# A change to a kernel

A Trainium2 kernel in raw Bass for eight cores. Each change is traced through the code before it is run; then its result is given, and at the end why.

## The inputs

From the reference program:

~~~python
D_MODEL = 1024
BATCH = 2
SEQ = 8192
DEPTH = 1
GRID_W = 64
CTX_LEN = 256
HEAD_DIM = 64
N_Q_HEADS = 8
N_KV_HEADS = 2
GQA_GROUP = N_Q_HEADS // N_KV_HEADS
WINDOW = 128
BLOCK = 128
ROPE_BASE = 10000.0
ROPE_PAIRS = HEAD_DIM // 4
N_GMLP_GROUPS = 8
GMLP_GROUP_DIM = 64
GMLP_WIDTH = N_GMLP_GROUPS * GMLP_GROUP_DIM
CHUNK = 128
FFN_HIDDEN = ((8 * D_MODEL // 3 + 255) // 256) * 256
Q_W = N_Q_HEADS * HEAD_DIM
KV_W = N_KV_HEADS * HEAD_DIM
IN_SPLITS = (Q_W, Q_W + KV_W, Q_W + 2 * KV_W, Q_W + 2 * KV_W + GMLP_WIDTH,
             Q_W + 2 * KV_W + 2 * GMLP_WIDTH, Q_W + 2 * KV_W + 2 * GMLP_WIDTH + D_MODEL)
IN_W = Q_W + 2 * KV_W + 2 * GMLP_WIDTH + 2 * D_MODEL
LN_EPS = 1e-5
NEG_INF = -1e30
DEEPNORM_ALPHA = (2 * DEPTH) ** 0.25
DEEPNORM_BETA = (8 * DEPTH) ** -0.25
kernel_name = 'hybrid_window_gqa_gmlp_dit_block'
def setup_inputs(seed: int = 0) -> dict:
    key = jax.random.key(seed)
    ks = jax.random.split(key, 21)
    f32 = jnp.float32
    def nrm(k, shape, s):
        return jax.random.normal(k, shape, f32) * s
    return {
        'x': nrm(ks[0], (BATCH, SEQ, D_MODEL), 1.0),
        'c': nrm(ks[1], (BATCH, D_MODEL), 1.0),
        'ctx': nrm(ks[2], (BATCH, CTX_LEN, D_MODEL), 1.0),
        'c_ctx': nrm(ks[3], (D_MODEL,), 1.0),
        'w_ada': nrm(ks[4], (DEPTH, D_MODEL, 6 * D_MODEL), 0.5 * D_MODEL ** -0.5),
        'b_ada': nrm(ks[5], (DEPTH, 6 * D_MODEL), 0.02),
        'w_in': nrm(ks[6], (DEPTH, D_MODEL, IN_W), D_MODEL ** -0.5),
        'attn_sink': nrm(ks[7], (DEPTH, N_Q_HEADS), 0.5),
        'gmlp_ln_g': 1.0 + nrm(ks[8], (DEPTH, GMLP_WIDTH), 0.02),
        'gmlp_ln_b': nrm(ks[9], (DEPTH, GMLP_WIDTH), 0.02),
        'w_spatial': nrm(ks[10], (DEPTH, N_GMLP_GROUPS, CHUNK, CHUNK), CHUNK ** -0.5),
        'b_spatial': 1.0 + nrm(ks[11], (DEPTH, N_GMLP_GROUPS, CHUNK), 0.02),
        'w_branch_a': nrm(ks[12], (DEPTH, Q_W, D_MODEL), Q_W ** -0.5),
        'w_branch_b': nrm(ks[13], (DEPTH, GMLP_WIDTH, D_MODEL), GMLP_WIDTH ** -0.5),
        'w_out': nrm(ks[14], (DEPTH, D_MODEL, D_MODEL), DEEPNORM_BETA * D_MODEL ** -0.5),
        'ln1_g': 1.0 + nrm(ks[15], (DEPTH, D_MODEL), 0.02),
        'ln1_b': nrm(ks[16], (DEPTH, D_MODEL), 0.02),
        'w_ffn_in': nrm(ks[17], (DEPTH, D_MODEL, 2 * FFN_HIDDEN), D_MODEL ** -0.5),
        'w_ffn_out': nrm(ks[18], (DEPTH, FFN_HIDDEN, D_MODEL), DEEPNORM_BETA * FFN_HIDDEN ** -0.5),
        'ln2_g': 1.0 + nrm(ks[19], (DEPTH, D_MODEL), 0.02),
        'ln2_b': nrm(ks[20], (DEPTH, D_MODEL), 0.02),
    }
~~~

## The kernel

This version passes the check below. Parts that the changes do not touch are left out, as marked.

~~~python
import numpy as np
from contextlib import ExitStack
import concourse.bass as bass
import concourse.mybir as mybir
from concourse.bass_utils import run_bass_kernel_spmd
F32 = mybir.dt.float32
BF16 = mybir.dt.bfloat16
AF = mybir.ActivationFunctionType
ALU = mybir.AluOpType
NCORES = 8
D = 1024
T = 2048
NT = 16
TH = 2304
NTH = 18
CTX = 256
# ... lines 17 to 27 left out
class Op:
    __slots__ = ('id', 'eng', 'fn', 'deps', 'dur', 'lat', 'prio', 'dma', 'bytes', 'succ', 'npred', 'ready', 'pos',
                 'need', 'vc', 'vdma', 'sem', 'semval', 'tick', 'est', 'last')
class Rec:
    def __init__(self):
        self.calls = []
    def __getattr__(self, name):
        def f(*a, **kw):
            self.calls.append((name, a, kw))
            return self
        return f
# ... lines 39 to 45 stand in the diff
        self.ops = []
        self.cells = {}
    @staticmethod
    def is_ap(x):
        return hasattr(x, 'ap') and hasattr(x, 'offset') and hasattr(x, 'tensor')
    def cells_of(self, ap):
# ... lines 52 to 55 left out
        if name not in ('arena', 'psum'):
            n = 1 + sum(s * (k - 1) for s, k in dims)
            return [(name, i) for i in range(off // (128 * D), (off + n - 1) // (128 * D) + 1)]
# ... lines 59 to 76 left out
    def free(ap):
        n = 1
        for s, k in list(ap.ap)[1:]:
            n *= int(k)
        return n
    def cost(self, eng, name, a, kw, out, ins):
# ... lines 83 to 92 left out
            return 0.2 + max(n, self.free(ins[0])) / 985.0
        if eng == 'dve':
            if name == 'bn_stats':
                return 0.155 + self.free(ins[0]) / 960.0
# ... lines 97 to 103 stand in the diff
                return 0.1 + n / 1200.0
            if name == 'tensor_tensor':
                if kw.get('op') == ALU.pow:
                    return 0.56
# ... lines 108 to 111 left out
    def packets(eng, src, dst):
        total = 1
        for _, k in dst.ap:
            total *= int(k)
        run = 1
        for st, k in reversed([(int(a), int(b)) for a, b in dst.ap][1:]):
# ... lines 118 to 120 left out
        esz = 4 if (src if eng == 'pool' else dst).dtype == F32 else 2
# ... lines 122 to 126 left out
    def op(self, eng, fn, dur=None, prio=None, after=(), order=()):
# ... lines 128 to 130 left out
        o.id = len(self.ops)
# ... lines 132 to 138 left out
        for name, a, kw in rec.calls:
# ... lines 140 to 155 left out
        o.dur = total if dur is None else dur
# ... lines 157 to 199 left out
    def schedule(self):
# ... lines 201 to 213 left out
        order = {e: [] for e in self.ENG}
# ... lines 215 to 300 left out
        self.order = order
        self.est = max(free.values())
    def emit(self, nc, es):
        self.schedule()
        ops, order = self.ops, self.order
# ... lines 306 to 323 left out
        for o in seq:
# ... lines 325 to 342 left out
            if o.dma:
                bits[o.id] = ndma
                for k, last in enumerate(sem_last):
# ... lines 346 to 350 left out
                else:
                    o.sem = len(sem_last)
                    o.semval = 16
                    sem_last.append(o)
# ... lines 355 to 387 left out
def build_nc(debug_stop=None):
    nc = bass.Bass("TRN2", target_bir_lowering=False)
    es = ExitStack()
    G = Graph()
    def din(name, shape):
        return nc.dram_tensor(name, list(shape), F32, kind="ExternalInput").ap()
    xh = din("xh", [TH, D])
    ctxb = din("ctxb", [CTX, D])
    cvec_d = din("cvec", [128, 16])
    wada_d = din("wada", [24, 128, 8 * 256])
    badac_d = din("badac", [128, 128])
    badabc_d = din("badabc", [128, 2048])
    wqk_d = din("wqk", [5, 128, 8 * 128])
    wu_d = din("wu", [4, 128, 8 * 128])
    wv_d = din("wv", [128, 8 * 128])
    wvb_d = din("wvb", [128, 8 * 512])
    wc1_d = din("wc1", [8, 128, 24 * 128])
    wout_d = din("wout", [128, 8 * 1024])
    wst_d = din("wst", [128, 8 * 128])
    bsbc_d = din("bsbc", [128, 512])
    wff1_d = din("wff1", [NR, 128, 8 * 512])
    wff2_d = din("wff2", [NR, 128, FG * 1024])
    ropec_d = din("ropec", [128, TH])
    ropes_d = din("ropes", [128, TH])
    masks_d = din("masks", [128, 4 * 128])
    ident_d = din("ident", [128, 128])
    perm_d = din("perm", [128, 128])
    esink_d = din("esink", [128, 8])
    glgc_d = din("glgc", [128, 8])
# ... lines 417 to 421 left out
    arena = es.enter_context(nc.sbuf_tensor("arena", [128, ARENA_BYTES // 2], BF16))
    psum = es.enter_context(nc.psum_tensor("psum", [128, 4096], F32))
    def at(kib, dtype, *shape):
        off = int(kib * KB)
        esz = 4 if dtype == F32 else 2
        n = int(np.prod(shape))
        assert off % 32 == 0 and off + n * esz <= ARENA_BYTES, (off, n * esz)
        a = arena[:, off // 2: off // 2 + n * esz // 2]
        if dtype == F32:
            a = a.bitcast(F32)
        if len(shape) == 2:
            a = a.rearrange('p (a b) -> p a b', a=shape[0])
        elif len(shape) == 3:
            a = a.rearrange('p (a b c) -> p a b c', a=shape[0], b=shape[1])
        elif len(shape) == 4:
            a = a.rearrange('p (a b c d) -> p a b c d', a=shape[0], b=shape[1], c=shape[2])
        return a
    def bk(i, n=1):
        return psum[:, i * 512:(i + n) * 512]
    def bkb(i):
        return psum[:, i * 512:(i + 1) * 512].bitcast(BF16)
    def flat(a):
        return a.rearrange('p a b -> p (a b)') if len(a.shape) == 3 else a
    cst = [0]
    def const(dtype, *shape):
        esz = 4 if dtype == F32 else 2
        off = cst[0]
        cst[0] += (int(np.prod(shape)) * esz + 31) // 32 * 32
        return at(off / KB, dtype, *shape)
    ident = const(BF16, 128)
    perm = const(BF16, 128)
    masks = const(BF16, 4, 128)
    esink = const(F32, 8)
# ... lines 455 to 458 left out
    sc = const(BF16, 16)
    glgc = const(F32, 8)
    bias2 = const(F32, 4, 128)
    g2bc = const(F32, 1024)
    neghalf = const(F32, 8)
    NST = 12
    stt = const(F32, NST, 16)
    mvr = const(F32, NST, 8)
# ... lines 467 to 473 stand in the diff
    merged = [at(94, BF16, 8, 8, 128), at(126, BF16, 8, 8, 128)]
    kT = at(120, BF16, TH)
    kcT = at(124.5, BF16, CTX)
    vaug = at(125, BF16, NTH, 2, 66)
    vcaug = at(129.75, BF16, 2, 2, 66)
    vnp = [at(102, BF16, 8, 512), at(131, BF16, 8, 512)]
# ... lines 480 to 489 stand in the diff
    wu = at(154, BF16, 4, 8, 128)
    wvb = at(162, BF16, 8, 512)
    hcT = at(170, BF16, 8, CTX)
    ropec = at(174, F32, TH)
    ropes = at(183, F32, TH)
    qraw = [at(192 + i, BF16, 512) for i in range(2)]
# ... lines 496 to 502 stand in the diff
    yatm = [at(168 + i, BF16, 512) for i in range(2)]
    wc1 = [at(x, BF16, 24, 128) for x in (154, 160, 142, 182, 188)]
    th = [at(150, F32, 2, 512), at(174, F32, 2, 512), at(178, F32, 2, 512)]
    woutb = at(182, BF16, 8, 1024)
    wstage = at(198, F32, 1024)
    xr2 = [at(46, F32, D), at(62, F32, D)]
    ln1g = at(50, F32, D)
    ln1b = at(66, F32, D)
    xnb2 = [at(166 + 2 * i, BF16, D) for i in range(2)]
    w1 = [at(198, BF16, 8, 512), at(142, BF16, 8, 512), at(158, BF16, 8, 512)]
    w2 = [at(x, BF16, FG, 1024) for x in (54, 58, 70, 74, 46)]
    w2st = [at(170, F32, 512), at(180, F32, 512)]
    sgb = [at(172 + 2 * i, F32, 512) for i in range(2)]
    actb = [at(x, BF16, FG, 1024) for x in (176, 150, 154, 50, 62, 66)]
    y0 = [at(182 + 4 * i, F32, D) for i in range(2)]
# ... lines 518 to 527 stand in the diff
            def f(e, i0=i0):
                for i in range(i0, min(i0 + part, n)):
                    r = e.matmul(out, lhsT=pairs[i][0], rhs=pairs[i][1], start=(i == 0), stop=(i == n - 1))
                return r
            o = G.op('pe', f)
        return o
    st_i = [0]
    def stats(src, n, both=False):
        s = st_i[0] % NST
        st_i[0] += 1
        st, mv = stt[:, s], mvr[:, s]
        for i in range(n // 512):
            G.op('dve', lambda e, i=i: e.bn_stats(out=st[:, 6 * i:6 * i + 6], in_=src[:, 512 * i:512 * i + 512]))
        G.op('dve', lambda e: e.bn_aggr(out=mv[:, 0:2], in_=st[:, 0:6 * (n // 512)]))
        G.op('dve', lambda e: e.tensor_scalar(out=mv[:, 2:3], in0=mv[:, 1:2], scalar1=EPS, scalar2=None, op0=ALU.add))
        G.op('dve', lambda e: e.tensor_scalar(out=mv[:, 5:6], in0=mv[:, 0:1], scalar1=-1.0, scalar2=None, op0=ALU.mult))
        G.op('pool', lambda e: e.tensor_tensor(out=mv[:, 3:4], in0=mv[:, 2:3], in1=neghalf[:, 0:1], op=ALU.pow))
        if both:
            G.op('pool', lambda e: e.tensor_scalar(out=mv[:, 4:5], in0=mv[:, 5:6], scalar1=mv[:, 3:4], scalar2=1.0,
                                                   op0=ALU.mult, op1=ALU.mult))
            return mv[:, 3:4], mv[:, 4:5]
        return mv[:, 3:4], mv[:, 5:6]
    class Banks:
        def __init__(self, *b):
            self.b, self.i = b, 0
        def __call__(self):
            self.i += 1
            return self.b[(self.i - 1) % len(self.b)]
    def col_block(h, w, bank):
        kind, q = {0: 0, 1: 1, 3: 2, 4: 3}[h // 4], h % 4
        pm = bk(bank)[:, 0:4]
        def f(e):
            for s in range(2):
                for k in range(8):
                    r = e.matmul(pm[:, 2 * s:2 * s + 2], lhsT=w[:, k, s * 128:(s + 1) * 128], rhs=sc[:, k:16:8],
                                 start=(k == 0), stop=(k == 7))
            return r
        G.op('pe', f, dur=16 * 0.055)
        dst, ba = modc[:, kind, q, 0:4], badac[:, kind, q, 0:4]
        if kind in (1, 3):
            G.op('dve', lambda e: e.scalar_tensor_tensor(out=dst, in0=pm, scalar=1.0, in1=ba, op0=ALU.add, op1=ALU.add))
        else:
            G.op('dve', lambda e: e.tensor_tensor(out=dst, in0=pm, in1=ba, op=ALU.add))
    def bc_block(h, w, bank):
        which, q = (0, h - 8) if h < 12 else (1, h - 20)
        gi = which * 4 + q
        pb = bk(bank)[:, 0:256]
        bsl = bslice[h % 2]
        load(bsl, badabc_d[:, gi * 256:(gi + 1) * 256])
        mm(pb, [(scb[:, k, :], w[:, k, :]) for k in range(8)])
        dst = (g2bc if which else g1bc)[:, q * 256:(q + 1) * 256]
        G.op('dve', lambda e: e.tensor_tensor(out=dst, in0=pb, in1=bsl, op=ALU.add))
        if which == 0:
            G.op('dve', lambda e: e.tensor_scalar(out=dst, in0=dst, scalar1=0.5, scalar2=None, op0=ALU.mult))
    def mcol(kind, chunk, which):
# ... lines 583 to 610 stand in the diff
                    out=dst, in_=pt, func=AF.Identity, scale=sc_, bias=sh_))
            else:
                G.op('dve', lambda e, pt=pt, dst=dst, sc_=sc_, sh_=sh_: e.tensor_scalar(
                    out=dst, in0=pt, scalar1=sc_, scalar2=sh_, op0=ALU.mult, op1=ALU.add))
    qk_i = [0]
    def qk_unit(m, hcol, n, dst, banks, pbanks):
        pq, ps = bk(banks())[:, 0:n], bk(pbanks())[:, 0:n]
        r = qk_i[0] % 2
        qk_i[0] += 1
        mm(pq, [(wqk[:, m, k, :], hT[:, k, hcol:hcol + n]) for k in range(8)])
        qr = qraw[r][:, 0:n]
        a, b_ = rt[r][:, 0, 0:n], rt[r][:, 1, 0:n]
        G.op('act', lambda e: e.activation(out=qr, in_=pq, func=AF.Copy))
        G.op('pe', lambda e: e.matmul(ps, lhsT=perm, rhs=qr, start=True, stop=True))
        G.op('dve', lambda e: e.tensor_tensor(out=a, in0=pq, in1=ropec[:, hcol:hcol + n], op=ALU.mult))
        G.op('dve', lambda e: e.tensor_tensor(out=b_, in0=ps, in1=ropes[:, hcol:hcol + n], op=ALU.mult))
        G.op('pool', lambda e: e.tensor_tensor(out=dst, in0=a, in1=b_, op=ALU.add))
    def k_unit(g, banks, pbanks=None):
# ... lines 629 to 635 stand in the diff
        dst = (vaug if kind == 'x' else vcaug)[:, ti, :, 0:64]
        pv = bk(banks())[:, 0:128]
        mm(pv, [(src[:, k, ti * 128:(ti + 1) * 128], wv[:, k, :]) for k in range(8)], 8)
        G.op('act', lambda e: e.activation(out=dst, in_=pv.rearrange('p (a b) -> p a b', a=2), func=AF.Copy))
    def kc_unit(banks):
        pq = bk(banks())[:, 0:CTX]
        mm(pq, [(wqk[:, 4, k, :], hcT[:, k, :]) for k in range(8)])
        G.op('act', lambda e: e.activation(out=kcT, in_=pq, func=AF.Copy))
# ... lines 644 to 667 stand in the diff
            ks = srcs[s][0]
            def f(e, b0=b0, ks=ks):
                for kv in range(2):
                    i = e.matmul(bk(b0 + kv), lhsT=ks[kv * 64:(kv + 1) * 64, :], rhs=qT[kv * 64:(kv + 1) * 64, g, :, tt],
                                 start=True, stop=True)
                return i
            G.op('pe', f, dur=0.23)
            G.op('act', lambda e, s=s, b0=b0: e.activation(out=flat(P[:, s]), in_=bk(b0, 2), func=AF.Exp, scale=0.125),
                 after=gelus[-1:])
            if s in (0, 2):
                mi = (0 if j == 0 else 1) if s == 0 else (3 if j == NT - 1 else 2)
                G.op('dve', lambda e, s=s, mi=mi: e.tensor_tensor(
                    out=P[:, s], in0=P[:, s], in1=masks[:, mi:mi + 1, :].to_broadcast([128, 8, 128]), op=ALU.mult))
        pf = bk(bk_misc())
        def f(e):
            for c in range(4):
                for gi in range(2):
                    i = e.matmul(pf[gi * 64:(gi + 1) * 64, c * 128:(c + 1) * 128],
                                 lhsT=vn(j)[:, (2 * c + gi) * 64:(2 * c + gi + 1) * 64], rhs=wst[:, 2 * c + gi, :],
                                 start=True, stop=True)
            return i
        G.op('pe', f, dur=0.25)
        sb = sbt[j % 2]
        for c in range(4):
            G.op('dve', lambda e, c=c: e.scalar_tensor_tensor(
                out=sb[:, c * 128:(c + 1) * 128], in0=pf[:, c * 128:(c + 1) * 128], scalar=glgc[:, c:c + 1],
                in1=bias2[:, c, :], op0=ALU.mult, op1=ALU.add))
        G.op('dve', lambda e: e.tensor_tensor(out=ybT[:, g, :, tt], in0=sb.rearrange('p (a b) -> p a b', a=4),
                                              in1=guT[:, g, :, tt], op=ALU.mult))
        ya = yatm[j % 2]
        ob = bk(4).rearrange('p (g d) -> p g d', g=4)
        for kv in range(2):
            def f(e, kv=kv):
                for h in range(4):
                    for s in range(5):
                        i = e.matmul(ob[:, h, 0:65], lhsT=P[:, s, kv * 4 + h, :], rhs=srcs[s][1][:, kv, 0:65],
                                     start=(s == 0), stop=(s == 4))
                return i
            G.op('pe', f, dur=20 * 0.038)
            dn = dens[:, j % 2, kv]
            G.op('dve', lambda e, kv=kv, dn=dn: e.tensor_tensor(out=dn[:, 0:4], in0=ob[:, :, 64], in1=esk[:, 4 * kv:4 * kv + 4],
                                                                op=ALU.add))
            G.op('dve', lambda e, dn=dn: e.reciprocal(out=dn[:, 4:8], in_=dn[:, 0:4]))
            G.op('dve', lambda e, kv=kv, dn=dn: e.tensor_tensor(
                out=ya[:, kv * 256:(kv + 1) * 256].rearrange('p (g d) -> p g d', g=4), in0=ob[:, :, 0:64],
                in1=dn[:, 4:8].unsqueeze(2).to_broadcast([128, 4, 64]), op=ALU.mult))
        pt = bkb(bk_misc())
        def f(e):
            for c in range(4):
                i = e.transpose(pt[:, c * 128:(c + 1) * 128], ya[:, c * 128:(c + 1) * 128], ident)
            return i
        G.op('pe', f, dur=0.25)
        G.op('dve', lambda e: e.tensor_copy(out=yaT[:, g, :, tt], in_=pt[:, 0:512].rearrange('p (a b) -> p a b', a=4)))
# ... lines 721 to 723 left out
    def c1_load(i):
        cast_load(flat(c1_slot(i)), wc1_d[i % 8])
    def c1_unit(i, g, banks):
        w = c1_slot(i)
# ... lines 728 to 734 stand in the diff
            G.op('act', lambda e, x=x, pg=pg: e.activation(out=t2[:, x], in_=pg, func=AF.Tanh, scale=0.5))
        for x, y in enumerate((yaT, ybT)):
            pa = bk(banks())
            mm(pa, [(w[:, 4 * x + k, :], y[:, g, k, :]) for k in range(4)])
            G.op('dve', lambda e, x=x, pa=pa: e.scalar_tensor_tensor(out=t2[:, x], in0=t2[:, x], scalar=1.0, in1=pa,
                                                                     op0=ALU.add, op1=ALU.mult))
        dst = merged[g // 2][:, 4 * (g % 2):4 * (g % 2) + 4, m, :]
        G.op('pool', lambda e: e.tensor_tensor(
            out=dst, in0=t2[:, 0].rearrange('p (a b) -> p a b', a=4),
            in1=t2[:, 1].rearrange('p (a b) -> p a b', a=4), op=ALU.add))
    def wout_step(k):
        load(wstage, wout_d[:, k * 1024:(k + 1) * 1024])
# ... lines 747 to 753 stand in the diff
            hs = slice(half * 512, (half + 1) * 512)
            mm(pm, [(merged[t // 8][:, t % 8, k, :], woutb[:, k, hs]) for k in range(8)])
            G.op('dve', lambda e, pm=pm, hs=hs: e.scalar_tensor_tensor(out=w[:, hs], in0=x[:, hs], scalar=ALPHA, in1=pm,
                                                                       op0=ALU.mult, op1=ALU.add))
        rstd, nmr = stats(w, 1024, True)
        G.op('act', lambda e: e.activation(out=w, in_=w, func=AF.Identity, scale=rstd, bias=nmr))
        G.op('pool', lambda e: e.tensor_tensor(out=w, in0=w, in1=ln1g, op=ALU.mult))
        G.op('pool', lambda e: e.tensor_tensor(out=w, in0=w, in1=ln1b, op=ALU.add))
        rstd2, nmr2 = stats(w, 1024, True)
# ... lines 763 to 766 left out
        for h in range(2):
            def f(e, h=h):
                pt = bkb(tb[h]).rearrange('p (c t q) -> p c t q', c=4, t=2)
                for c in range(4):
                    r = e.transpose(pt[:, c, p], xn[:, (4 * h + c) * 128:(4 * h + c + 1) * 128], ident)
                return r
            G.op('pe', f, dur=4 * 0.058)
        if p:
            for c in range(8):
                pt = bkb(tb[c // 4])[:, (c % 4) * 256:(c % 4 + 1) * 256]
                G.op('act', lambda e, c=c, pt=pt: e.activation(
                    out=h2T[:, c, (t - 1) * 128:(t + 1) * 128], in_=pt, func=AF.Identity,
                    scale=mcol(3, c, 0), bias=mcol(2, c, 0)))
    def load_w1(i):
        cast_load(flat(w1[i % 3]), wff1_d[i % NR])
    w2st_i = [0]
    def load_w2(i):
        for q in range(2 * FG):
            stg = w2st[w2st_i[0] % 2]
            w2st_i[0] += 1
            fi, hs = q // 2, slice((q % 2) * 512, (q % 2 + 1) * 512)
# ... lines 788 to 818 left out
    G.finals = []
    held = []
    def tail(t, b0):
# ... lines 822 to 825 left out
        st, mv = stt[:, s], mvr[:, s]
# ... lines 827 to 829 left out
        if t == NT - 1:
# ... lines 831 to 836 left out
            for h in range(2):
                G.op('dve', lambda e, h=h: e.scalar_tensor_tensor(
                    out=bk(b0 + h), in0=bk(b0 + h), scalar=mv[:, 0:1], in1=ln2g[:, half(h)], op0=ALU.subtract,
                    op1=ALU.mult))
            held[0]()
            for h in range(2):
                G.op('dve', lambda e, h=h: e.scalar_tensor_tensor(
                    out=acc[:, half(h)], in0=bk(b0 + h), scalar=rs, in1=ln2b[:, half(h)], op0=ALU.mult,
                    op1=ALU.add))
                G.finals.append(load(out_d[t * 128:(t + 1) * 128, half(h)], acc[:, half(h)]))
            return
        for h in range(2):
            G.op('dve', lambda e, h=h: e.scalar_tensor_tensor(
                out=bk(b0 + h), in0=bk(b0 + h), scalar=1.0, in1=acc[:, half(h)], op0=ALU.mult, op1=ALU.add,
                accum_out=st[:, h:h + 1]))
        G.op('dve', lambda e: e.tensor_scalar(out=mv[:, 0:1], in0=st[:, 0:1], scalar1=st[:, 1:2], scalar2=-1.0 / D,
                                              op0=ALU.add, op1=ALU.mult))
        G.op('act', lambda e: e.activation(out=junk, in_=bk(b0, 2), func=AF.Square, bias=mv[:, 0:1], scale=1.0,
                                           accum_out=st[:, 8:9]))
        yy = bk(b0, 2) if t == NT - 2 else y
        G.op('dve', lambda e: e.scalar_tensor_tensor(out=yy, in0=bk(b0, 2), scalar=mv[:, 0:1], in1=ln2g, op0=ALU.add,
                                                     op1=ALU.mult))
        G.op('dve', lambda e: e.tensor_scalar(out=rs, in0=st[:, 8:9], scalar1=1.0 / D, scalar2=EPS, op0=ALU.mult,
                                              op1=ALU.add))
        G.op('pool', lambda e: e.tensor_tensor(out=rs, in0=rs, in1=neghalf[:, 0:1], op=ALU.pow))
        def close():
            if t == NT - 2:
                G.op('dve', lambda e: e.scalar_tensor_tensor(out=acc, in0=yy, scalar=rs, in1=ln2b, op0=ALU.mult,
                                                             op1=ALU.add))
            else:
                G.op('act', lambda e: e.activation(out=acc, in_=y, func=AF.Copy, scale=rs))
                G.op('pool', lambda e: e.tensor_tensor(out=acc, in0=acc, in1=ln2b, op=ALU.add))
            G.finals.append(load(out_d[t * 128:(t + 1) * 128, :], acc))
        if t == NT - 2:
            held.append(close)
        else:
# ... lines 873 to 950 stand in the diff
            i = e.matmul(pr[(g % 2) * 64:(g % 2 + 1) * 64, (g // 2) * 128:(g // 2 + 1) * 128], lhsT=ones, rhs=wst[:, g, :],
                         start=True, stop=True)
        return i
    G.op('pe', f)
    for c in range(4):
        G.op('dve', lambda e, c=c: e.scalar_tensor_tensor(
            out=bias2[:, c, :], in0=pr[:, c * 128:(c + 1) * 128], scalar=glgc[:, 4 + c:5 + c], in1=bias2[:, c, :],
            op0=ALU.mult, op1=ALU.add))
    G.op('act', lambda e: e.activation(out=esk, in_=esink, func=AF.Exp), after=gelus[-1:])
    B67 = Banks(6, 7)
    k_unit(2, B67, bk_misc)
# ... lines 962 to 972 stand in the diff
                if vs:
                    v_unit(vs.pop(0), B67)
    c1_load(0)
    c1_load(1)
    for f in fill:
        f()
    for i in range(2, 5):
        c1_load(i)
    c1 = [(m, 0) for m in range(4)]
    for m in range(8):
# ... lines 983 to 989 stand in the diff
        if g == 1 and m < 3:
            c1_load(m + 5)
        if g == 1 and m >= 5:
            c1_load(m + 3)
        if g == 1 and m == 4:
            for k in range(8):
                wout_step(k)
# ... lines 997 to 1004 stand in the diff
    B0126 = Banks(0, 1, 2, 6)
    for m in range(8):
        c2(m, B34)
# ... lines 1008 to 1013 left out
    B4 = Banks(4)
# ... lines 1015 to 1019 left out
    for half in range(2):
        base = half * NR
        sets = [(0, 1), (2, 3), (4, 5), (6, 7), (8, 9, 10)] if half == 0 else [(0, 1), (2, 3), (4, 5), (6, 7, 8, 9, 10)]
        seq.append((half, [tuple(base + r for r in s) for s in sets]))
    GUB = Banks(0, 1, 6)
# ... lines 1025 to 1038 left out
        todo.append([u for i in s for u in gu_round(i)])
# ... lines 1040 to 1050 left out
    for n, s in enumerate(allsets):
        half = s[0] // NR
        fill = list(todo[n + 1]) if n + 1 < len(todo) else []
        per = -(-len(fill) // 8)
# ... lines 1055 to 1058 left out
        for q in range(8):
            t = 8 * half + q
            tick()
            if n == len(allsets) - 1:
                b0 = (2, 4, 0, 6)[q % 4]
            else:
                b0 = 2 if n < 2 or dn_i[0] % 2 == 0 else 4
            dn(s, t, b0, lastset)
            dn_i[0] += 1
            lo, hi = q * per, (q + 1) * per
            if n == len(allsets) - 2:
                lo, hi = q * 3 // 2, (q + 1) * 3 // 2 if q < 7 else len(fill)
            if n < 3 and q == 6:
                hi = lo
            elif n < 3 and q == 7:
                lo -= per
            for u in fill[lo:hi]:
# ... lines 1076 to 1082 left out
        if n == 1:
            load(ln2g, ln2g_d)
            load(ln2b, ln2b_d)
    G.emit(nc, es)
    es.close()
# ... lines 1088 to 1094 stand in the diff
    C = np.zeros((64, TH), np.float64)
    Sg = np.zeros((64, TH), np.float64)
    for d in range(64):
        p_ = rows if d < 32 else cols
# ... lines 1099 to 1101 left out
        C[d] = np.cos(ang)
        Sg[d] = -np.sin(ang) if dd < 16 else np.sin(ang)
    C = C.astype(np.float32)
    Sg = Sg.astype(np.float32)
    return np.concatenate([C, C], 0), np.concatenate([Sg, Sg], 0)
def _perm_matrix():
    P = np.zeros((128, 128), np.float32)
# ... lines 1109 to 1114 left out
def prep_inputs(inp):
    f = lambda a: np.ascontiguousarray(np.asarray(a, dtype=np.float32))
# ... lines 1117 to 1124 left out
    def ktile(w):
        n = w.shape[1]
        return np.ascontiguousarray(w.reshape(8, 128, n).transpose(1, 0, 2)).reshape(128, 8 * n)
    wada_t = np.ascontiguousarray(w_ada.reshape(8, 128, 24, 256).transpose(2, 1, 0, 3)).reshape(24, 128, 2048)
# ... lines 1129 to 1133 left out
    wqk = pieces(w_in[:, qkcols])
    wu = pieces(w_in[:, 768:1280])
    wv = ktile(w_in[:, 640:768])
    wvb = ktile(w_in[:, 1280:1792])
# ... lines 1138 to 1148 left out
    wst = np.ascontiguousarray(w_s.transpose(2, 0, 1)).reshape(128, 8 * 128)
# ... lines 1150 to 1154 left out
    glgc = np.ascontiguousarray(np.concatenate([glg.reshape(4, 128).T, glb.reshape(4, 128).T], 1))
    badac = np.zeros((128, 4, 4, 8), np.float32)
    for kind, off in enumerate((0, 1024, 3072, 4096)):
        col = b_ada[off:off + 1024].reshape(4, 2, 128).transpose(2, 0, 1)
        for which in range(2):
            badac[:, kind, :, which:4:2] = col
    badac = badac.reshape(128, 128)
    badabc = np.ascontiguousarray(np.broadcast_to(
        np.concatenate([b_ada[2048:3072], b_ada[5120:6144]])[None, :], (128, 2048)))
    wff1 = np.zeros((NR, 128, 8, 512), np.float32)
    wff2 = np.zeros((NR, 128, FG, 1024), np.float32)
# ... lines 1166 to 1174 left out
    ident = np.eye(128, dtype=np.float32)
    perm = _perm_matrix()
    ki = np.arange(128)[:, None]
    qi = np.arange(128)[None, :]
    maskP = (ki >= qi).astype(np.float32)
    maskN = (ki <= qi).astype(np.float32)
    zero = np.zeros((128, 128), np.float32)
    bc = lambda v: np.ascontiguousarray(np.broadcast_to(v[None, :], (128, v.shape[0])))
    shared = dict(wada=wada_t, badac=badac, badabc=badabc, wqk=wqk, wu=wu, wv=wv, wvb=wvb, wc1=wc1, wout=wout_t,
                  wst=wst, bsbc=bsbc, wff1=wff1, wff2=wff2, ident=ident, perm=perm, esink=bc(sink),
                  glgc=glgc, ln1g=bc(ln1g), ln1b=bc(ln1b), ln2g=bc(ln2g), ln2b=bc(ln2b))
    in_maps = []
    for core in range(NCORES):
        b = core // 4
        seg = core % 4
        start = seg * T
        xhalo = np.zeros((TH, D), np.float32)
# ... lines 1192 to 1197 stand in the diff
        rc, rs = _rope_tables(start)
        mk = np.stack([zero if seg == 0 else maskP, maskP, maskN, zero if seg == 3 else maskN], 1).reshape(128, 512)
        m = dict(shared)
        m.update(xh=xhalo, ctxb=np.ascontiguousarray(ctx[b]), cvec=cv, ropec=rc, ropes=rs, masks=np.ascontiguousarray(mk))
        in_maps.append(m)
    return in_maps
_NC_CACHE = {}
def kernel(**inputs):
# ... lines 1206 to 1209 left out
    res = run_bass_kernel_spmd(nc, in_maps, core_ids=list(range(NCORES)))
    out = np.zeros((2, SEQ, D), np.float32)
    for core in range(NCORES):
        b = core // 4
        seg = core % 4
        out[b, seg * T:(seg + 1) * T] = res.results[core]["out"]
    return out
~~~

## The check

Each version is built for the chip and then run in the instruction-level simulator with its race detector on. The run must end, and the outputs must be finite and agree with the reference within bounds. A version can fail by a data race, a semaphore race, a deadlock, NaN or inf, wrong values, a read of memory that it has not written, or a refusal by the build. The simulator fills memory that was never written with NaN and refuses most reads of bytes that still belong to an earlier tile.

## Change 1, to the kernel above

~~~diff
--- before.py
+++ after.py
@@ -39,7 +39,7 @@
 class Graph:
     ENG = ('pe', 'act', 'dve', 'pool', 'sp')
     ENGINES = 16.0
-    MARGIN = 1.0
+    MARGIN = 2.0
     PEMARGIN = 0.2
     XMARGIN = 0.15
     def __init__(self):
@@ -97,7 +97,7 @@
             fast = half_in and out.dtype == BF16 and name in ('tensor_tensor', 'tensor_copy')
             fast |= name == 'tensor_scalar' and not ps_in
             if name == 'scalar_tensor_tensor' and not ps_in and not half_in:
-                return 0.2 + n / 455.0
+                return 0.2 + n / 960.0
             return (0.2 if name == 'scalar_tensor_tensor' else 0.155) + n / (1920.0 if fast else 960.0)
         if eng == 'pool':
             if name == 'memset':
@@ -467,7 +467,7 @@
     dens = const(F32, 2, 2, 8)
     assert cst[0] <= 10 * KB, cst[0]
     hT = at(10, BF16, 8, TH)
-    h2T = hT[:, :, 128:128 + T]
+    h2T = hT[:, :, 0:T]
     qT = yaT = at(46, BF16, 4, 4, 512)
     guT = ybT = at(62, BF16, 4, 4, 512)
     xmid = [at(78 + 4 * t, F32, D) for t in range(NT)]
@@ -480,10 +480,11 @@
     wst = at(139, BF16, 8, 128)
     ones = at(141, BF16, 64)
     wada0 = [at(46 + 4 * i, BF16, 8, 256) for i in range(8)]
-    NXR = 4
-    xr = [at(78 + 4 * i, F32, D) for i in range(NXR)]
-    wada1 = [at(94 + 4 * i, BF16, 8, 256) for i in range(2)]
-    xnb = [at(110 + 2 * i, BF16, D) for i in range(2)]
+    xr = [at(x, F32, D) for x in (78, 82, 86, 90, 102, 106, 131, 135)]
+    def xslot(n):
+        return xr[n if n < 8 else n % 4]
+    wada1 = [at(98, BF16, 8, 256), at(88, BF16, 8, 256)]
+    xnb = [at(x, BF16, D) for x in (110, 112, 94, 96)]
     gvb = [at(114 + 2 * i, F32, 512) for i in range(3)]
     wqk = at(142, BF16, 5, 8, 128)
     wv = at(152, BF16, 8, 128)
@@ -496,7 +497,7 @@
     rt = [at(194 + 4 * i, F32, 2, 512) for i in range(2)]
     g1bc = at(202, F32, 1024)
     bslice = [at(206, F32, 256), at(148, F32, 256)]
-    wada1b = [at(88, BF16, 8, 256), at(194, BF16, 8, 256)]
+    wada1b = [at(194, BF16, 8, 256), at(88, BF16, 8, 256)]
     scb = at(170, BF16, 8, 128)
     PT = [at(78, BF16, 5, 8, 128), at(110, BF16, 5, 8, 128)]
     sbt = [at(166, F32, 512), at(172, F32, 512)]
@@ -518,10 +519,22 @@
     junk = at(190, F32, D)
     ln2b = at(166, F32, D)
     ln2g = at(194, F32, D)
-    def load(dst, src, **kw):
-        return G.op('sp', lambda e: e.dma_start(out=dst, in_=src), **kw)
-    def cast_load(dst, src, **kw):
-        return G.op('pool', lambda e: e.dma_start(out=dst, in_=src, max_dma_last_dim=4096), **kw)
+    spq = []
+    def load(dst, src, queued=False, **kw):
+        if queued and spq:
+            kw['order'] = spq[-1:]
+        o = G.op('sp', lambda e: e.dma_start(out=dst, in_=src), **kw)
+        if queued:
+            spq.append(o)
+        return o
+    fifo = []
+    def cast_load(dst, src, queued=False, **kw):
+        if queued and fifo:
+            kw['order'] = list(kw.get('order', ())) + fifo[-1:]
+        o = G.op('pool', lambda e: e.dma_start(out=dst, in_=src, max_dma_last_dim=4096), **kw)
+        if queued:
+            fifo.append(o)
+        return o
     def mm(out, pairs, part=4):
         n = len(pairs)
         for i0 in range(0, n, part):
@@ -583,28 +596,34 @@
         i = (chunk % 2) * 2 + which
         return modc[:, kind, chunk // 2, i:i + 1]
     tiles = [('x', i) for i in range(NTH)] + [('c', i) for i in range(2)]
-    def a1_pair(i, b0, split, after=(), loads=True):
-        which = 0 if tiles[2 * i][0] == 'x' else 1
-        for p in range(2):
-            n = 2 * i + p
-            kind, ti = tiles[n]
-            src, dst = xr[n % NXR], xnb[n % 2]
-            if loads:
-                load(src, (ctxb if which else xh)[ti * 128:(ti + 1) * 128, :], after=after)
-            rstd, neg = stats(src, 1024)
-            G.op('pool', lambda e, src=src, dst=dst, rstd=rstd, neg=neg: e.tensor_scalar(
-                out=dst, in0=src, scalar1=neg, scalar2=rstd, op0=ALU.add, op1=ALU.mult))
-            for h in range(2):
-                def f(e, h=h, dst=dst, p=p):
-                    pt = bkb(b0 + h).rearrange('p (c t q) -> p c t q', c=4, t=2)
-                    for c in range(4):
-                        r = e.transpose(pt[:, c, p], dst[:, (4 * h + c) * 128:(4 * h + c + 1) * 128], ident)
-                    return r
-                G.op('pe', f, dur=4 * 0.058)
-        ti = tiles[2 * i][1]
+    def x_load(n, **kw):
+        kind, ti = tiles[n]
+        src = (ctxb if kind == 'c' else xh)[ti * 128:(ti + 1) * 128, :]
+        if 4 <= n < 8:
+            return cast_load(xslot(n), src, queued=True, **kw)
+        return load(xslot(n), src, queued=True, **kw)
+    nx = [0]
+    def a1(first, n, banks, split=False):
+        kind, ti = tiles[first]
+        which = 0 if kind == 'x' else 1
+        w = 128 * n
+        xs = []
+        for i in range(n):
+            src, dst = xslot(first + i), xnb[nx[0] % 4]
+            nx[0] += 1
+            rstd, mu = stats(src, 1024)
+            G.op('pool', lambda e, src=src, dst=dst, rstd=rstd, mu=mu: e.tensor_scalar(
+                out=dst, in0=src, scalar1=mu, scalar2=rstd, op0=ALU.add, op1=ALU.mult))
+            xs.append(dst)
         for c in range(8):
-            pt = bkb(b0 + c // 4)[:, (c % 4) * 256:(c % 4 + 1) * 256]
-            dst = (hcT if which else hT)[:, c, ti * 128:(ti + 2) * 128]
+            pt = bk(banks())[:, 0:w]
+            def f(e, c=c, pt=pt):
+                for i in range(n):
+                    r = e.matmul(pt[:, i * 128:(i + 1) * 128], lhsT=xs[i][:, c * 128:(c + 1) * 128], rhs=ident,
+                                 start=True, stop=True)
+                return r
+            G.op('pe', f, dur=n * 0.058)
+            dst = (hcT if which else hT)[:, c, ti * 128:ti * 128 + w]
             sc_, sh_ = mcol(1, c, which), mcol(0, c, which)
             if c % 2 == 0 or not split:
                 G.op('act', lambda e, pt=pt, dst=dst, sc_=sc_, sh_=sh_: e.activation(
@@ -629,7 +648,7 @@
         n = 512 if g < 4 else 256
         qk_unit(4, g * 512, n, kT[:, g * 512:g * 512 + n], banks, pbanks or banks)
     def q_unit(m, g, banks, pbanks=None):
-        qk_unit(m, 128 + g * 512, 512, qT[:, g, m, :], banks, pbanks or banks)
+        qk_unit(m, g * 512, 512, qT[:, g, m, :], banks, pbanks or banks)
     def v_unit(n, banks):
         kind, ti = tiles[n]
         src = hT if kind == 'x' else hcT
@@ -644,24 +663,25 @@
     gelus = []
     def u_unit(m, g, banks):
         pq = bk(banks())
-        mm(pq, [(wu[:, m, k, :], hT[:, k, 128 + g * 512:128 + (g + 1) * 512]) for k in range(8)])
+        mm(pq, [(wu[:, m, k, :], hT[:, k, g * 512:(g + 1) * 512]) for k in range(8)])
         gelus.append(G.op('act', lambda e: e.activation(out=guT[:, g, m, :], in_=pq, func=AF.Gelu_apprx_tanh)))
     def vn(t):
         return vnp[t // 8][:, t % 8]
     def vb_unit(t, banks):
         pq = bk(banks())
-        mm(pq, [(hT[:, k, (t + 1) * 128:(t + 2) * 128], wvb[:, k, :]) for k in range(8)])
+        mm(pq, [(hT[:, k, t * 128:(t + 1) * 128], wvb[:, k, :]) for k in range(8)])
         gv = gvb[t % 3]
         gelus.append(G.op('act', lambda e: e.activation(out=gv, in_=pq, func=AF.Gelu_apprx_tanh)))
-        rstd, neg = stats(gv, 512)
-        G.op('pool', lambda e: e.tensor_scalar(out=vn(t), in0=gv, scalar1=neg, scalar2=rstd, op0=ALU.add, op1=ALU.mult))
+        rstd, mu = stats(gv, 512)
+        G.op('pool', lambda e: e.tensor_scalar(out=vn(t), in0=gv, scalar1=mu, scalar2=rstd, op0=ALU.add, op1=ALU.mult))
     att_i = [0]
     bk_qk = Banks(0, 2)
     bk_misc = Banks(5)
     def att(j):
         g, tt = j // 4, slice((j % 4) * 128, (j % 4 + 1) * 128)
         P = PT[j % 2]
-        srcs = [(kT[:, (j + s) * 128:(j + s + 1) * 128], vaug[:, j + s]) for s in range(3)]
+        where = [j - 1 if j else NT, j, j + 1 if j < NT - 1 else NT + 1]
+        srcs = [(kT[:, p * 128:(p + 1) * 128], vaug[:, p]) for p in where]
         srcs += [(kcT[:, s * 128:(s + 1) * 128], vcaug[:, s]) for s in range(2)]
         for s in (0, 2, 1, 3, 4):
             b0 = bk_qk()
@@ -728,7 +748,7 @@
         m = i % 8
         t2 = th[c1_i[0] % 3]
         c1_i[0] += 1
-        ht = slice(128 + g * 512, 128 + (g + 1) * 512)
+        ht = slice(g * 512, (g + 1) * 512)
         for x in range(2):
             pg = bk(banks())
             mm(pg, [(w[:, 8 + 8 * x + k, :], hT[:, k, ht]) for k in range(8)])
@@ -747,7 +767,7 @@
         G.op('pool', lambda e: e.tensor_tensor(out=woutb[:, k, :], in0=wstage, in1=g1bc, op=ALU.mult))
     def c2(t, banks):
         x = xr2[t % 2]
-        load(x, xh[(t + 1) * 128:(t + 2) * 128, :])
+        load(x, xh[t * 128:(t + 1) * 128, :])
         w = xmid[t]
         for half in range(2):
             pm = bk(banks())
@@ -873,78 +893,120 @@
             close()
     load(cvec, cvec_d)
     load(flat(badac.rearrange('p a b c -> p a (b c)')), badac_d)
+    for n in range(4):
+        x_load(n)
     G.op('pool', lambda e: e.memset(neghalf, -0.5))
-    cast_load(ident, ident_d)
-    cast_load(perm, perm_d)
     G.op('act', lambda e: e.activation(out=sc, in_=cvec, func=AF.Silu))
-    for i, h in enumerate((0, 4, 1, 5, 2, 6, 3, 7)):
-        wl = cast_load(flat(wada0[i]), wada_d[h])
-        col_block(h, wada0[i], i % 2)
-    for m in (4, 0, 1, 2, 3):
-        lq = cast_load(flat(wqk[:, m]), wqk_d[m])
-    for m in range(4):
-        lu = cast_load(flat(wu[:, m]), wu_d[m])
+    first = (0, 4, 1, 5, 2, 6, 3, 7)
+    def first_load(i):
+        return cast_load(flat(wada0[i]), wada_d[first[i]], queued=True)
+    first_load(0)
+    cast_load(ident, ident_d, queued=True)
+    for i in range(1, 6):
+        first_load(i)
+    cast_load(flat(wu[:, 0]), wu_d[0], queued=True)
+    cast_load(flat(wu[:, 1]), wu_d[1], queued=True)
+    first_load(6)
+    l0 = first_load(7)
+    cast_load(flat(wu[:, 2]), wu_d[2], queued=True)
+    cast_load(flat(wu[:, 3]), wu_d[3], queued=True)
+    cast_load(flat(wqk[:, 4]), wqk_d[4], queued=True)
+    cast_load(perm, perm_d, queued=True)
     def rope_load(a, b, after):
-        load(ropec[:, a:b], ropec_d[:, a:b], after=after)
-        load(ropes[:, a:b], ropes_d[:, a:b], after=after)
-    def x_load(n):
-        return cast_load(xr[n % NXR], xh[n * 128:(n + 1) * 128, :], order=[lu])
-    a1_pair(0, 2, True)
-    a1_pair(1, 4, True)
-    a1_pair(2, 6, True)
-    rope_load(0, 640, [lq])
-    lx = [x_load(n) for n in range(6, 10)]
-    rope_load(640, 1152, [lu])
-    lw = cast_load(flat(wv), wv_d, order=lx)
-    lv = cast_load(flat(wvb), wvb_d, order=[lw])
-    cast_load(flat(masks), masks_d, order=[lv])
-    lw = cast_load(flat(wst), wst_d, order=[lv])
-    load(esink, esink_d, after=[lv])
-    load(glgc, glgc_d, after=[lv])
-    load(flat(bias2), bsbc_d, after=[lv])
+        load(ropec[:, a:b], ropec_d[:, a:b], queued=True, after=after)
+        load(ropes[:, a:b], ropes_d[:, a:b], queued=True, after=after)
+    for i in range(8):
+        col_block(first[i], wada0[i], i % 2)
+    a1(0, 4, Banks(2, 3, 4, 5, 6, 7), True)
+    rope_load(0, 512, [l0])
+    x_load(4)
+    x_load(5)
+    cast_load(flat(wqk[:, 0]), wqk_d[0], queued=True)
+    x_load(6)
+    lq = cast_load(flat(wqk[:, 1]), wqk_d[1], queued=True)
+    x_load(7)
+    cast_load(flat(wqk[:, 2]), wqk_d[2], queued=True)
+    lx = cast_load(flat(wqk[:, 3]), wqk_d[3], queued=True)
+    lw = cast_load(flat(wv), wv_d, queued=True)
+    lv = cast_load(flat(wvb), wvb_d, queued=True)
+    rope_load(512, 1024, [lq])
+    for n in range(8, 12):
+        x_load(n, after=[lx])
     G.op('pool', lambda e: e.memset(vaug[:, :, :, 64:66], 1.0))
     G.op('pool', lambda e: e.memset(vcaug[:, :, :, 64:66], 1.0))
     G.op('pool', lambda e: e.memset(ones, 1.0))
     ada = [12, 13, 14, 15, 16, 17, 18, 19, 8, 9, 10, 11, 20, 21, 22, 23]
-    ada_i = [0]
+    ada_i, ada_n = [0], [0]
+    def ada_slot(i):
+        return (wada1 if i < 8 else wada1b)[i % 2]
+    def ada_load():
+        i = ada_n[0]
+        ada_n[0] += 1
+        if i < 16:
+            cast_load(flat(ada_slot(i)), wada_d[ada[i]], order=[lw])
     def ada_step(bank):
         i = ada_i[0]
         ada_i[0] += 1
-        w = (wada1 if i < 8 else wada1b)[i % 2]
-        cast_load(flat(w), wada_d[ada[i]], after=[lw])
-        (bc_block if ada[i] // 4 in (2, 5) else col_block)(ada[i], w, bank)
+        if i < 16:
+            (bc_block if ada[i] // 4 in (2, 5) else col_block)(ada[i], ada_slot(i), bank)
+            ada_load()
     A2B = Banks(0, 1, 2, 3, 4, 5)
-    for g in range(4):
-        if g == 0:
-            a1_pair(3, 6, False, loads=False)
-        elif g < 3:
-            a1_pair(2 * g + 2, 6, False, after=[lv], loads=g > 1)
-            if g == 1:
-                rope_load(1152, 1664, [lv])
-                rope_load(1664, TH, [lw])
-            a1_pair(2 * g + 3, 6, False, after=[lv])
-            if g == 1:
-                a1_pair(9, 6, False, after=[lw])
-        else:
-            a1_pair(8, 6, False)
-        if g < 2:
-            k_unit(g, A2B)
-            for m in range(4):
-                q_unit(m, g, A2B)
+    B67 = Banks(6, 7)
+    def qk(g):
+        k_unit(g, A2B)
         for m in range(4):
-            u_unit(m, g, A2B)
-            if g:
-                if m < 3 and ada_i[0] < 8:
-                    ada_step(A2B())
-        for t in range(4 * g, 4 * g + 4):
-            vb_unit(t, A2B)
-            if g < 2:
-                v_unit(t, A2B)
-        if g == 1:
-            kc_unit(A2B)
-            v_unit(18, A2B)
-            v_unit(19, A2B)
-            G.op('dve', lambda e: e.tensor_copy(out=scb, in_=sc[:, 0:8].unsqueeze(2).to_broadcast([128, 8, 128])))
+            q_unit(m, g, A2B)
+    for m in range(4):
+        u_unit(m, 0, A2B)
+    k_unit(0, A2B)
+    for m in range(2):
+        q_unit(m, 0, A2B)
+    a1(4, 4, B67)
+    for m in range(2, 4):
+        q_unit(m, 0, A2B)
+    for m in range(4):
+        u_unit(m, 1, A2B)
+    qk(1)
+    cast_load(flat(wst), wst_d, queued=True)
+    lw = cast_load(flat(masks), masks_d, queued=True)
+    rope_load(1024, TH, [lw])
+    load(esink, esink_d, after=[lw])
+    load(glgc, glgc_d, after=[lw])
+    load(flat(bias2), bsbc_d, after=[lw])
+    for t in range(8):
+        vb_unit(t, A2B)
+        v_unit(t, A2B)
+        if t == 3:
+            a1(8, 4, B67)
+            for n in range(12, 16):
+                x_load(n)
+    for m in range(4):
+        u_unit(m, 2, A2B)
+    for t in range(8, 12):
+        vb_unit(t, A2B)
+    a1(12, 4, B67)
+    for n in range(16, 20):
+        x_load(n)
+    ada_load()
+    for m in range(4):
+        u_unit(m, 3, A2B)
+        if m == 0:
+            a1(16, 2, B67)
+        if m == 2:
+            a1(18, 2, B67)
+            ada_load()
+        if m == 3:
+            ada_step(A2B())
+    for t in range(12, 16):
+        vb_unit(t, A2B)
+        if t % 2:
+            ada_step(A2B())
+    kc_unit(A2B)
+    v_unit(18, A2B)
+    v_unit(19, A2B)
+    k_unit(4, A2B)
+    v_unit(16, A2B)
+    G.op('dve', lambda e: e.tensor_copy(out=scb, in_=sc[:, 0:8].unsqueeze(2).to_broadcast([128, 8, 128])))
     pr = bk(A2B())
     def f(e):
         for g in range(8):
@@ -962,11 +1024,12 @@
     v_unit(8, B67)
     v_unit(9, B67)
     fill = [lambda m=m: q_unit(m, 2, B67, bk_misc) for m in range(4)]
-    fill += [lambda: k_unit(3, B67, bk_misc), lambda: k_unit(4, B67, bk_misc)]
+    fill += [lambda: k_unit(3, B67, bk_misc)]
     fill += [lambda m=m: q_unit(m, 3, B67, bk_misc) for m in range(4)]
-    vs = list(range(10, 18))
+    vs = [10, 11, 12, 13, 14, 15, 17]
     for j in range(4):
         att(j)
+        ada_step(bk_misc())
         for q in range(3):
             if fill:
                 fill.pop(0)()
@@ -983,7 +1046,9 @@
         c1 += [(m, 1)] + ([(m + 4, 0)] if m < 4 else [])
     wo = 0
     att(4)
+    ada_step(bk_misc())
     att(5)
+    ada_step(bk_misc())
     nj = 6
     for n, (m, g) in enumerate(c1):
         c1_unit(m, g, B67)
@@ -997,8 +1062,7 @@
         if nj < NT:
             att(nj)
             nj += 1
-        if ada_i[0] < 16:
-            ada_step(bk_misc())
+        ada_step(bk_misc())
     load(ln1g, ln1g_d)
     load(ln1b, ln1b_d)
     B34 = Banks(3, 4)
@@ -1088,7 +1152,7 @@
     nc._graph = G
     return nc
 def _rope_tables(start):
-    pos = np.arange(start - 128, start - 128 + TH)
+    pos = np.concatenate([np.arange(start, start + T), np.arange(start - 128, start), np.arange(start + T, start + T + 128)])
     rows = (pos // 64).astype(np.float64)
     cols = (pos % 64).astype(np.float64)
     inv = 10000.0 ** (-np.arange(16, dtype=np.float64) / 16)
@@ -1192,6 +1256,7 @@
         lo = max(start - 128, 0)
         hi = min(start + T + 128, SEQ)
         xhalo[lo - (start - 128): hi - (start - 128)] = x[b, lo:hi]
+        xhalo = np.concatenate([xhalo[128:128 + T], xhalo[0:128], xhalo[128 + T:]], 0)
         cv = np.zeros((128, 16), np.float32)
         cv[:, 0:8] = c[b].reshape(8, 128).T
         cv[:, 8:16] = c_ctx.reshape(8, 128).T
~~~

### Trace

1. Inventory in diff order.
   - `MARGIN` 1.0 to 2.0, and one DVE cost divisor.
   - `h2T` becomes `hT[:, :, 0:T]`.
   - `xr` has eight slots (78, 82, 86, 90, 102, 106, 131, 135). `wada1` is at 98/88 and `xnb` at 110/112/94/96. `wada1b` is swapped to 194/88.
   - `load` and `cast_load` gain `queued` chains.
   - `a1_pair` becomes `a1`, with matmul by `ident` into fp32 PSUM.
   - Columns for q, u, vb and c1 start at 0; `att` uses `where`; `c2` reads `xh[t*128]`.
   - The opening program, the `ada` prefetch, and the k/v order are rewritten.
   - `_rope_tables` and `xhalo` are permuted.

2. What orders accesses? Ops are traced in program order into `self.cells`, with the bodies left out. The passing version depends on it for every buffer reuse. So the test is whether program order gives the right value to each read. `MARGIN` and the cost divisor are estimates on the printed lines; their use in `schedule` is left out.

3. Token layout. `xhalo` becomes own 0..2047, left halo 2048..2175, right halo 2176..2303. `pos` is concatenated in the same order. In `att`, j=0 gives `[16, 0, 1]`, j=7 gives `[6, 7, 8]`, j=15 gives `[14, 15, 17]`. Slot s=0 is still the previous block and s=2 the next, so masks 0/1 and 2/3 match. `c2` reads row t*128, which is own tile t. u, q, vb, c1 and `h2T` all start at column 0. No reader keeps the old +128. Closed.

4. Is the new transpose legal and right? `lhsT=xs[i][:, c*128:(c+1)*128]` times `rhs=ident` gives the chunk transposed. Both are BF16 in SBUF, and the output is fp32 in PSUM. Width w is 512 for n=4, so 2048 bytes, exactly one bank; n=2 uses 256. Each start=True matmul is complete by itself on disjoint columns. The Trainium skill's PSUM page says `first_mm` clears bits and not data, so earlier columns keep their values. ACT or DVE then reads all w written columns. The closures capture parameters `n` and list `xs`, with `c` and `pt` bound as defaults, so late calls see the same values.

5. x slots. Tiles 0..3 load to `xr[0..3]`, read by `a1(0,4)`. Tiles 4..7 load to 102, 106, 131, 135 and are read by `a1(4,4)`, before `vb_unit(0)` writes `vn(0)` at 102 and `vb_unit(8)` writes at 131. Tiles 8..11 return to `xr[0..3]` after `a1(0,4)`; 12..15 load after `a1(8,4)`; 16..19 after `a1(12,4)`. Then `a1(16,2)` reads slots 0, 1 and `a1(18,2)` reads 2, 3. Each load precedes its reader and follows the former one.

6. `xnb`: four slots at 110, 112, 94, 96, each 2 KiB, reach 114 and 98. `gvb` starts at 114 and `wada1[0]` at 98, so they only touch. `nx` runs 0..19 modulo 4, and each group of four is consumed by its own matmuls before the next group's pool writes in program order.

7. `wada1[1]` at 88..92 overlaps `xr[2]` (86..90) and `xr[3]` (90..94). Is it loaded too early? The first `ada_load()` is i=0 to 98. The second, i=1 to 88, comes at m == 2 after `a1(18, 2, B67)`, the last reader of those slots. PT[0] occupies 78..88 and stops at the slot's edge. Closed.

8. The ada sequence: two loads ahead. Step 0 at m=3 loads 2; t=13 step 1 loads 3; t=15 step 2 loads 4; att j=0..3 run steps 3..6 and load 5..8; att(4) step 7 loads 9; att(5) step 8 loads 10; the c1 loop from n=0 runs 9..15, ending at n=6. Every step reads the slot filled for its own i, since `ada_slot` uses the same formula for load and use.

9. Load 8 goes to 194..198, which is `rt[0]`. Could a later `qk_unit` overwrite it? It is issued at j=3. `fill` holds 4+1+4 = 9 units, three popped per j, so j=0, 1, 2 empty it before `att(3)`. The last rope temporaries precede the load. At the other end, `woutb` spans 182..198; `wout_step` runs at (4,1), index n=12, after step 15 at n=6. `g1bc` blocks are steps 8..11, so it is complete by then.

10. Slot 98 against `merged[0]` (94..110): its last use is i=6 at j=3, before any `c1_unit`. `bslice[1]` at 148 lies in `wqk`; first used at step 9, after all q and k units. `scb` at 170 overlaps `hcT`; it is written after `kc_unit` and `v_unit(18)`, `v_unit(19)`, and before step 8 needs it.

11. k and v coverage. `att(0)` needs kT block 16 and vaug 16: `k_unit(4)` and `v_unit(16)` are now before it. Blocks 0..7 come in the loop, 8 and 9 before att, and `vs` has seven entries against nine fill pops, so 17 is written long before `att(15)`. kT groups 0, 1, 4, then 2, then 3 in fill; `att(11)` is the first to need group 3. Groups of `qT` 0, 1 come first and 2, 3 in fill. All nine units run.

12. Rope and constants. `rope_load(0,512)` precedes `k_unit(0)`, 512..1024 precedes `qk(1)`, and 1024..TH precedes `k_unit(4)` and `k_unit(2)`. `perm` precedes the first `qk_unit`; `ident` and `neghalf` precede `a1`. All eight kind 0 and 1 column blocks precede `a1`. `wst`, `masks`, `esink`, `glgc`, `bias2` load before their readers, and `wst` at 139..141 misses `xr[7]` ending at 139.

13. Can the queues cycle? Each `order` or `after` names an op already created, so all edges point backwards. SP loads waiting on `lx` or `lw` wait on pool DMAs that depend only on earlier ops. `load` with `queued=True` passes `order`, which `op` accepts. For DMA ordering, the DMA page says completion needs the semaphore; the queue chains carry no data dependence, so they are not relied on for data. Tiles 4..7 use fp32 to fp32 on the pool queue, which is a plain copy and legal there.

14. PSUM use: `col_block` on banks 0/1, `a1(0)` on 2..7, later `a1` on 6/7, others on 0..5, ada steps on bank 5 beside `pf` and `pt`. Each allocation is consumed in program order before its reuse. Semaphore assignment in `emit` is unchanged but left out, so its count cannot be formed.

15. Weighing: no fault is found. The riskiest new access is the prefetch of ada block 8 into 194..198 over `rt[0]`, closed by the nine-entry `fill` being empty after j=2; next is block 1 at 88 over `xr[2]` and `xr[3]`, closed by `a1(18, 2, B67)` preceding it. What remains is risk in the unseen scheduler. The forecast is a pass.

Verdict before the run: it passes the check (chance of passing: 88 in 100).

### Result

The version passed the check. It also gave the right result on a Trainium2 chip.

## Why change 1 passed

A near version read memory that it had not written, or went out of bounds:

~~~text
RuntimeError: Attempt to read data for sbuf tensor arena (id: 6) accessed memory that's uninitialized
~~~

From that version to this one (the hunks that bear on the fault; 7 others are left out):

~~~diff
--- before.py
+++ after.py
@@ -915,7 +916,7 @@
         load(ropec[:, a:b], ropec_d[:, a:b], queued=True, after=after)
         load(ropes[:, a:b], ropes_d[:, a:b], queued=True, after=after)
-    a1(0, 4, Banks(2, 3, 4, 5, 6, 7), True)
     for i in range(8):
         col_block(first[i], wada0[i], i % 2)
+    a1(0, 4, Banks(2, 3, 4, 5, 6, 7), True)
     rope_load(0, 512, [l0])
     x_load(4)
~~~

The opening is where it could most easily have broken. In `a1`, each evacuation takes `mcol(1, c, which)` as scale and `mcol(0, c, which)` as bias. These are slices of `modc`, whose only printed writer is `col_block`. The kept order is `col_block(first[i], wada0[i], i % 2)` for i = 0 to 7, then `a1(0, 4, Banks(2, 3, 4, 5, 6, 7), True)`. `first` holds h = 0 to 7, which covers kinds 0 and 1 in all four quarters, so both columns of all eight chunks are written before the first read.

The near version traced `a1(0, 4, ...)` before that loop. No write of `modc` had been recorded when its readers were traced, so no edge could make them wait for the later adds. The read may then come first. The message names `arena` and uninitialized memory, which fits this order. It does not name the instruction, so the `a1` evacuation on ACT or DVE is the likely reader. The declaration of `modc` is not printed.

The deciding rule comes from the code, read with the message: the graph takes dependencies from the order of the `G.op` calls, so a producer must be traced before its consumer. The bodies of `op` and `cells_of` are left out.

The trace in hindsight. The forecast was right. Step 12 decided it: "All eight kind 0 and 1 column blocks precede `a1`" closes exactly what the near version got wrong. Step 15 ranked a different access as riskiest.

Step 14 is false in "ada steps on bank 5 beside `pf` and `pt`". Steps 0, 1 and 2 call `ada_step(A2B())`, drawn from banks 0 to 5 in turn. Only the other 13 of 16 use `bk_misc`, bank 5. Its "others on 0..5" is false too: `k_unit(2, B67, bk_misc)`, the `v_unit` calls from tile 8 to 15 and 17, the q and k units in `fill`, and the `c1_unit` calls in the `c1` loop draw from `B67`, banks 6 and 7.

Step 2 rested on the left-out tracking code, and steps 13 and 14 partly on the left-out `schedule` and `emit`. The passed check settles their doubts about cycles and semaphore assignment for this version. The chip result was also right. That the near version would harm a chip run is not run.

To carry over. When a change reorders the opening of a kernel whose dependencies come from trace order, check that each read of a small table used as scale or bias, such as `modc`, is traced after the writes of the columns it reads.
